# A change to a kernel

A Trainium2 kernel in raw Bass. Each change is traced through the code before it is run; then its result is given, and at the end why.

## The inputs

From the reference program:

~~~python
D_MODEL = 1024
BATCH = 1
SEQ = 256
DEPTH = 2
N_EVEN = (DEPTH + 1) // 2
N_ODD = DEPTH // 2
D_FF = 2816
N_MOD = 9
EPS = 1e-6
ATT_HEADS = 4
ATT_QK_DIM = 64
ATT_V_DIM = 2 * ATT_QK_DIM
QK_COLS = ATT_HEADS * 2 * ATT_QK_DIM
ATT_WIDTH = ATT_HEADS * ATT_V_DIM
Q_BLOCK = 128
POOL_WINDOWS = (2, 4, 8, 16)
POOL_GROUPS = len(POOL_WINDOWS)
POOL_WIDTH = D_MODEL // 2
POOL_GROUP_DIM = POOL_WIDTH // POOL_GROUPS
AB_IN_WIDTH = 2 * QK_COLS + ATT_WIDTH + POOL_WIDTH
MIX_WIDTH = ATT_WIDTH + POOL_WIDTH
CONV_WIDTH = D_MODEL
CONV_K = 3
DN_HEADS = 4
DN_HEAD_DIM = 128
DN_KEY_DIM = DN_HEADS * DN_HEAD_DIM
DN_VAL_DIM = DN_HEADS * DN_HEAD_DIM
DN_CONV = 4
DN_CHUNK = 64
CV_CHANNELS = 512
CV_KERNEL = 31
MLA_HEADS = 4
MLA_Q_LORA = 384
MLA_KV_LORA = 256
MLA_NOPE = 128
MLA_ROPE = 64
MLA_V = 128
ATTN_BLOCK = 128
ROPE_THETA = 10000.0
N_BRANCHES = 3
DEEPNORM_ALPHA = (2 * DEPTH) ** 0.25
DEEPNORM_BETA = (8 * DEPTH) ** -0.25
NORM_EPS = 1e-5
D_IN = sum(IN_SIZES)
def setup_inputs(seed=0):
    out = dict(first_inputs(seed))
    for name, value in second_inputs(seed + 1).items():
        if name != "x":
            out[name + "_2"] = value
    return out
def setup_inputs(seed=0):
    import zlib
    import numpy as np
    out = dict(_drawn_inputs(seed))
    spreads = {}
    factors = {'qk_norm_g': 3.956,
     'lambda_q1': 8.0,
     'lambda_q2': 2.885,
     'subln_g': 2.708,
     'b_gate_2': 8.0,
     'dn_a_log_2': 4.011,
     'dn_dt_bias_2': 3.927,
     'dn_norm_w_2': 8.0,
     'cv_glu_b_2': 8.0,
     'cv_dw_b_2': 8.0,
     'cv_ln_g_2': 8.0,
     'cv_ln_b_2': 8.0,
     'cv_b_pw2_2': 8.0,
     'mla_q_norm_w_2': 8.0,
     'mla_w_uq_2': 2.761,
     'mla_kv_norm_w_2': 8.0}
    for name, (base, spread) in spreads.items():
        noise = np.random.default_rng([zlib.crc32(name.encode()), seed]).standard_normal(out[name].shape)
        drawn = base * np.exp(spread * noise) if base else spread * noise
        out[name] = jnp.asarray(drawn.astype(out[name].dtype))
    for name, factor in factors.items():
        out[name] = (out[name] * factor).astype(out[name].dtype)
    return out
~~~

## The kernel

This version passes the check below. Parts that the changes do not touch are left out, as marked.

~~~python
import math
from contextlib import ExitStack
import concourse.bass as bass
from concourse import mybir
F32 = mybir.dt.float32
F32R = mybir.dt.float32r
BF16 = mybir.dt.bfloat16
I32 = mybir.dt.int32
ALU = mybir.AluOpType
ACT = mybir.ActivationFunctionType
AX = mybir.AxisListType.X
ds = bass.ds
P = 128
T = 256
TT = T // P
D = 1024
# ... lines 17 to 19 left out
RING = 3
CH = 2048
# ... lines 22 to 29 left out
FFN_CH = 2 + 3 * (PAIRS - 1)
# ... lines 31 to 47 left out
def block_kernel(nc, a, out):
    keep = ExitStack()
    with keep:
# ... lines 51 to 54 left out
        raw = [sb(f"raw{i}", [P, CH]) for i in range(RING)]
        w_hi = [sb(f"w_hi{i}", [P, CH], F32R) for i in range(RING)]
        w_lo = [sb(f"w_lo{i}", [P, CH], F32R) for i in range(RING)]
        xt = sb("xt", [P, TT, D])
# ... lines 59 to 62 left out
        work = sb("work", [P, KT, T])
        silu_g = sb("silu_g", [P, 2 * T])
        hid = sb("hid", [P, 2 * T])
        hid_hi = sb("hid_hi", [P, TT, 2, P], F32R)
        hid_lo = sb("hid_lo", [P, TT, 2, P], F32R)
        ident = sb("ident", [P, P])
        ones = sb("ones", [P, P])
        diag = sb("diag", [P, 16, P])
# ... lines 71 to 78 left out
        sq_sum = sb("sq_sum", [P, TT])
        n_moment = sb("n_moment", [P, TT])
        n_rstd = sb("n_rstd", [P, TT])
        spare = sb("spare", [P, 2, 2, T])
# ... lines 83 to 107 left out
        def flat(t):
            names = " ".join(f"d{i}" for i in range(len(t.shape) - 1))
            return t[:].rearrange(f"p {names} -> p ({names})") if len(t.shape) > 2 else t[:]
# ... lines 111 to 136 left out
        lam = carve(4)
# ... lines 138 to 142 left out
        v_tok = carve(TT, 512)
        u_tok = carve(TT, 512)
        band0 = carve(4, T)
        band1 = carve(4, P)
# ... lines 147 to 156 left out
        x_work = shaped(flat(work), (TT, D))
# ... lines 158 to 194 left out
        raw_d, d_hi, d_lo = flat(work), flat(y_hi), flat(y_lo)
# ... lines 196 to 199 left out
        ps = keep.enter_context(nc.psum_tensor("ps", [P, 8, 512], F32))
        landed = [sem(f"landed{i}") for i in range(RING)]
        hi_ready = sem("hi_ready")
        lo_ready = sem("lo_ready")
# ... lines 204 to 215 left out
        lam_exp = sem("lam_exp")
# ... lines 217 to 224 left out
        x_new = sem("x_new")
        squares = sem("squares")
        moments = sem("moments")
        rstd_ready = sem("rstd_ready")
# ... lines 229 to 243 left out
        evac = sem("evac")
        y_made = sem("y_made")
        y_hi_ready = sem("y_hi_ready")
        y_lo_ready = sem("y_lo_ready")
# ... lines 248 to 259 left out
        hd_rows = sem("hd_rows")
        hd_scaled = sem("hd_scaled")
        pooled = sem("pooled")
        pool_mm = sem("pool_mm")
        pool_sum = sem("pool_sum")
        pool_in = sem("pool_in")
        lam_done = sem("lam_done")
        lam_mm = sem("lam_mm")
# ... lines 268 to 320 left out
        A_MIX = (FFN_CH, 3 * FFN_CH + A0_CH)
# ... lines 322 to 324 left out
        def chunk_cols(n):
            if n == B_MIX + 3:
                return KT * KR_AB
            return 1024 if B_MIX + 13 <= n < B_MIX + 13 + B_LOW or B_MIX + 36 <= n < B_MIX + 38 else CH
        class Place:
# ... lines 330 to 332 left out
            def count(self, back=0):
                return 3 * self.turns + (self.n - back)
            def slot(self):
                return self.n % RING
            def turn(self):
                return self.turns + self.n // RING
        def bc(ap, shape):
            return ap.broadcast_to(list(shape))
# ... lines 341 to 361 left out
        def score_at(it, heads):
            if heads == 2:
                return ps[:, 6 + it % 2, :].rearrange("p (j n) -> p j n", j=2)
# ... lines 365 to 371 stand in the diff
            return 6 + 3 * l + j
        def at_half(c, t, half):
# ... lines 374 to 393 left out
        def _(sp):
            at = Place()
            def slot_free(wait):
                if wait and at.n >= RING:
                    sp.wait_ge(lo_ready, at.count(RING - 1))
                return at.slot()
            def load(src, kt, wait=True):
# ... lines 401 to 403 left out
                if kt > 1:
                    sp.dma_start(dst[:, kt // 2:kt, :], src[:, kt // 2:kt, :]).then_inc(landed[s], 16)
                    sp.dma_start(dst[:, 0:kt // 2, :], src[:, 0:kt // 2, :]).then_inc(landed[s], 16)
                else:
                    sp.dma_start(dst[:, :, 0:n // 2], src[:, :, 0:n // 2]).then_inc(landed[s], 16)
                    sp.dma_start(dst[:, :, n // 2:n], src[:, :, n // 2:n]).then_inc(landed[s], 16)
                at.n += 1
            def load_gu(wg, wu, start, half, wait=True):
# ... lines 412 to 414 left out
                sp.dma_start(dst[:, :, 0:256], cols_of(wg, start)[:, ks, :]).then_inc(landed[s], 16)
                sp.dma_start(dst[:, :, 256:512], cols_of(wu, start)[:, ks, :]).then_inc(landed[s], 16)
# ... lines 417 to 430 left out
            def ffn_rest(wg, wu, wd, c, gains=None):
                def pair(i):
# ... lines 433 to 457 left out
            def mix_a0():
                w = a["w_in_ab"][0]
                v_cols, u_cols = cols_of(w, 1024, 512), cols_of(w, 1536, 512)
                load(v_cols[:, 0:4, :], 4)
                load(v_cols[:, 4:8, :], 4)
                load(u_cols[:, 0:4, :], 4)
                for j in range(4):
                    load(cols_of(w, 256 * j), KT)
                load(u_cols[:, 4:8, :], 4)
                for j in (2, 3, 0, 1):
                    load(rows_of(a["w_out_ab"][0], j), 2)
# ... lines 469 to 482 left out
            def load_kr_ab(w):
                s = slot_free(True)
                dst = raw[s][:, 0:KT * KR_AB].rearrange("p (k n) -> p k n", k=KT)
                sp.dma_start(dst[:, :, 0:64], cols_of(w, C_KR, 64)).then_inc(landed[s], 16)
                sp.dma_start(dst[:, :, 64:KR_AB], cols_of(w, C_AB, 8)).then_inc(landed[s], 16)
# ... lines 488 to 491 left out
            rows = [(77, 85, a["c"].rearrange("o (t p) -> (o t) p", p=P)),
# ... lines 493 to 499 left out
            for t in range(TT):
                sp.dma_start(xt[:, t, :], a["x"][0, t * P:(t + 1) * P, :]).then_inc(x_in, 16)
# ... lines 502 to 553 left out
            for t in range(TT):
                sp.wait_ge(h_ready, at_half(border_b(1, 2), t, 1))
                sp.dma_start(out[0, t * P:(t + 1) * P, :], xt[:, t, :]).then_inc(stored, 16)
            sp.wait_ge(stored, 16 * TT)
        @block.gpsimd
        def _(pool):
# ... lines 560 to 727 left out
        def _(pe):
# ... lines 729 to 771 left out
            def to_model(h, lw, vh, vl, t, first, final):
                n = len(vh)
                for k in range(n):
                    for b in range(2):
                        cols = slice(512 * b, 512 * b + 512)
# ... lines 777 to 805 left out
            def ffn(f, c, src, src_next, grp=None, params=None):
# ... lines 807 to 811 left out
                def pair(i, first=False, with_gates=False):
# ... lines 813 to 903 left out
            def head_rows(call, n, bank):
# ... lines 905 to 908 left out
                last.then_inc(hd_rows, 1)
            def attention(item0, heads, score, v_tiles, first=None, fill=None, last_turn=None):
                ahead_of = 2 if heads == 2 else 3
                def scores(it):
                    if it >= ahead_of:
                        pe.wait_ge(at_probs, item0 + (it - ahead_of + 1))
                    b = it // HEADS
                    for j in range(heads):
                        score(it % HEADS, j, b, score_at(it, heads)[:, j, 0:P * (b + 1)])
                        last = pe.matmul(score_at(it, heads)[:, j, P * b:P * b + P], ident_b[:], cmask_b[:],
                                         start=False, stop=True, skip_group_check=True)
                    last.then_inc(at_scores, 1)
                def turn(it):
                    pe.wait_ge(at_weights, item0 + (it + 1))
                    for kt in range(it // HEADS + 1):
                        last = pe.transpose(ps[:, 2, kt * P:kt * P + P], weights[:, kt * P:kt * P + P], ident[:])
                    last.then_inc(at_turned, 1)
                def values(it):
                    h, b = it % HEADS, it // HEADS
                    pe.wait_ge(at_copied, item0 + (it + 1))
                    if heads == 2:
                        dst = ps[:, b, P * h:P * h + P]
                    else:
                        dst = ps[:, h // 2, T * (h % 2) + P * b:T * (h % 2) + P * b + P]
                    for kt in range(b + 1):
                        last = pe.matmul(dst, v_tiles[:, kt, h * P:h * P + P], turned[:, kt, :],
                                         start=(kt == 0), stop=(kt == b))
                    last.then_inc(at_out, 1)
                for it in range(ahead_of):
                    scores(it)
                if first:
                    first()
                for it in range(8):
                    if it == 7 and last_turn:
                        last_turn()
                    turn(it)
                    if it + ahead_of < 8:
                        scores(it + ahead_of)
                    if fill:
                        fill(it)
                    values(it)
# ... lines 950 to 954 left out
            pe.transpose(ps[:, 0, 256:328], b_rows[:, 1, :], ident[0:72, 0:72]).then_inc(rows_turned, 1)
# ... lines 956 to 964 left out
            for _ in range(6):
                pe.matmul(ps[:, 3, :], ident[:], flat(vpad)[:, 0:512], start=True, stop=True)
            first_sums(1)
            ffn(0, 0, xn, xn, 1)
            def mix_a0():
                def by_tokens(s, first_k, t, bank):
                    h = w_hi[s][:].rearrange("p (k n) -> p k n", k=4)
                    lw = w_lo[s][:].rearrange("p (k n) -> p k n", k=4)
                    xs = slice(t * P, t * P + P)
# ... lines 974 to 982 left out
                x_ready(1, 0, 1)
                by_tokens(slots[1], 4, 0, 0)
# ... lines 985 to 995 stand in the diff
                used(by_tokens(slots[1], 4, 1, 1))
                pe.wait_ge(lam_exp, 1)
# ... lines 998 to 1005 left out
                def root_rows(call, banks):
                    pe.wait_ge(hd_diag, call + 1)
                    for i in range(8):
                        last = pe.matmul(ps[:, banks[i // 4], (i % 4) * P:(i % 4) * P + P], bc_half[:, 8 * call + i, :],
                                         ident[:], start=True, stop=True)
                    last.then_inc(hd_rows, 1)
                for j in range(4):
                    pe.wait_ge(evac, j + 1)
                    cols_chunk(j % 2, x_hi, x_lo)
                    if j == 2:
                        pe.wait_ge(evac, 4)
                        head_squares(range(4))
                pe.wait_ge(evac, 6)
                head_squares(range(4, 8))
# ... lines 1020 to 1027 stand in the diff
                    elif h == 0:
                        pe.wait_ge(hd_scaled, 1)
                    if j == 0:
                        pe.matmul(dst, qk[0:QK_DIM, h, P * b:P * b + P], qk[0:QK_DIM, 4 + h, 0:P * (b + 1)], start=True,
                                  stop=False, skip_group_check=True)
# ... lines 1033 to 1064 stand in the diff
                        out_slots.append(take(1))
                        pe.wait_ge(y_lo_ready, 2)
                        out_rows(out_slots[1], (6, 7), 0)
                        half_rows(0)
                def half_sums(t):
                    pe.wait_ge(hd_sq, t + 1)
                    for h in range(HEADS):
                        last = pe.matmul(ps[:, t, h:h + 1], work[:, h, t * P:t * P + P], ones[:, 0:1], start=True, stop=True)
# ... lines 1073 to 1083 stand in the diff
                half_sums(1)
                s3 = take(2)
                out_rows(s3, (2, 3), 0, final=True).then_inc(acc_ready, 1)
# ... lines 1087 to 1092 left out
            def mix_a1():
                def turn(j, first):
                    if not first:
                        pe.wait_ge(c_copied, j)
                    cols_chunk(0, x_hi, x_lo)
                    if not first:
                        pe.wait_ge(cx_read, j)
                    cols_chunk(1, x_hi, x_lo)
                    if not first:
                        pe.wait_ge(y_made, j + 2)
                    cols_chunk(2, x_hi, x_lo)
                turn(0, True)
# ... lines 1105 to 1133 left out
            def mix_b(l):
                evac0 = call_e(l, 0)
                def proj(g, n=256, waits=None):
                    if g >= 3:
                        pe.wait_ge(evac, evac0 + (g - 2))
# ... lines 1139 to 1200 left out
                pe.wait_ge(evac, evac0 + 15)
                for h in range(2):
                    pe.matmul(ps[:, 2 + h, :], ident[:], emat[:, 4 * h:4 * h + 4, :], start=True, stop=True,
                              skip_group_check=True)
                pe.wait_ge(tok_done, l + 1)
                for h in range(2):
                    for i, cs in half(h):
                        last = pe.matmul(ps[:, 6 + h, cs], emat[:, i, :], ident[:], start=(i % 4 == 0), stop=True,
                                         skip_group_check=True)
                    last.then_inc(d_mm, 1)
                for s in range(1, LEVELS):
# ... lines 1212 to 1221 left out
                    if s + 1 < LEVELS:
                        for h in range(2):
                            parts_ready(h)
                            for i, cs in half(h):
                                last = pe.matmul(ps[:, 6 + h, cs], emat[:, i, :], tmat[:, i, :], start=False, stop=True,
                                                 skip_group_check=True)
                            last.then_inc(d_mm, 1)
                    for h in range(2):
                        if s + 1 == LEVELS:
                            parts_ready(h)
                        for i, cs in half(h):
                            last = pe.matmul(ps[:, 2 + h, cs], tmat[:, i, :], emat[:, i, :], start=False, stop=True,
                                             skip_group_check=True)
# ... lines 1235 to 1271 left out
                pe.wait_ge(hd_scaled, l + 3)
# ... lines 1273 to 1325 left out
                pe.wait_ge(evac, evac0 + 25)
                def score(h, j, b, dst):
                    pe.matmul(dst, q_nope[:, h, P * b:P * b + P], k_nope[:, h, 0:P * (b + 1)], start=True, stop=False,
                              skip_group_check=True)
                    pe.matmul(dst, q_rope[:, h, P * b:P * b + P], k_rope[:, 0:P * (b + 1)], start=False, stop=False,
                              skip_group_check=True)
                def first():
                    cols_chunk(7, x_hi, x_lo)
                def fill(it):
                    g, m = 26 + it // 2, it % 2
                    if it < 6:
                        if it == 0:
                            pe.wait_ge(cv_scaled, l * 2 + 2)
                        elif m == 0:
                            pe.wait_ge(evac, evac0 + (g - 1))
                        cols_chunk(3 if g % 2 == 0 else 7, x_hi, x_lo, ms=(m,))
                attention(l * 8 + 8, 1, score, v_mla, first, fill)
                pe.wait_ge(evac, evac0 + 29)
# ... lines 1344 to 1363 left out
                turn_x(border_b(l, 1), 0, xt)
                used(out_rows(slots[2], (6, 7), 1, final=True))
            with pe.Fori(0, 2) as l:
                at.turns = l * LAYER_TURNS
                at.n = B0
                def turn_params():
                    pe.wait_ge(lay_rows, l * (11 * 16) + 11 * 16)
                    pe.transpose(ps[:, 3, 256:380], rows3[:], ident[0:124, 0:124])
                    pe.transpose(ps[:, 3, 0:58], rows1[:], ident[0:58, 0:58])
                    pe.transpose(ps[:, 3, 128:176], rows2[:], ident[0:48, 0:48]).then_inc(lay_turned, 1)
                ffn(l * 2 + 4, 3 * l + 6, xt, xt, params=turn_params)
                pe.wait_ge(lay_cols, l + 1)
                mixer_start(border_b(l, 0), xt)
                mix_b(l)
                ffn(l * 2 + 5, border_b(l, 1), xt, xt)
        @block.scalar
        def _(act):
            f = nc.scalar.activation
# ... lines 1382 to 1392 stand in the diff
                    convert()
            def chunk_done(n):
                act.wait_ge(chunk_used, 3 * at.turns + (n + 1))
            def squared(c, t):
                if c:
                    act.wait_ge(x_new, 2 * (c - 1) + t + 1)
                f(x_work[:, t, :], xt[:, t, :], ACT.Square, accum_out=sq_sum[:, t:t + 1]).then_inc(squares, 1)
            def normed(c, t):
                act.wait_ge(rstd_ready, 2 * c + t + 1)
                for half in range(2):
                    cols = slice(512 * half, 512 * half + 512)
                    f(xn[:, t, cols], xt[:, t, cols], ACT.Copy, scale=n_rstd[:, t:t + 1]).then_inc(h_ready, 1)
# ... lines 1405 to 1415 left out
            def rounded_x(c, t):
                for half in range(2):
                    act.wait_ge(xt_done, at_half(c, t, half))
                    f(x_hi[:, 4 * half:4 * half + 4, t * P:t * P + P], turned_x(t, half), ACT.Copy).then_inc(x_hi_ready, 1)
            def ffn(f_no, b, back, front=None, back_next=None):
# ... lines 1421 to 1426 left out
                def hid_rounded(count, tiles):
                    act.wait_ge(hid_turned, f_no * 12 + count)
                    t0, n = tiles[0], len(tiles)
                    f(hid_hi[:, t0:t0 + n, :, :], ps[:, 2, 2 * P * t0:2 * P * (t0 + n)]
                      .rearrange("p (t k n) -> p t k n", t=n, k=2), ACT.Copy).then_inc(hid_hi_ready, 1)
# ... lines 1432 to 1450 left out
                f(d_hi, raw_d, ACT.Copy).then_inc(d_hi_ready, 1)
# ... lines 1452 to 1480 left out
            def attention(item0, heads, scale, between=None):
                exps(0, item0, heads, scale)
                exps(1, item0, heads, scale)
                for it in range(8):
                    act.wait_ge(at_turned, item0 + (it + 1))
                    if it >= 1:
                        act.wait_ge(at_out, item0 + it)
                    n = it // HEADS + 1
                    f(turned[:, 0:n, :], ps[:, 2, 0:n * P].rearrange("p (k n) -> p k n", k=n), ACT.Copy).then_inc(at_copied, 1)
                    if it + 2 < 8:
                        exps(it + 2, item0, heads, scale)
                    if between:
                        between(it)
                if heads == 1:
                    act.wait_ge(at_out, item0 + 8)
            def two_banks(b):
                return ps[:, b:b + 2, :].rearrange("p b (k n) -> p (b k) n", k=2)
            def y_round(count0, made, src, pair):
                act.wait_ge(y_made, made)
# ... lines 1500 to 1511 stand in the diff
                    src = ps[:, j % 2, :].rearrange("p (k n) -> p k n", k=2)
                    f(qk[:, 2 * j:2 * j + 2, :], src, ACT.Copy)
                    f(work[:, 2 * j:2 * j + 2, :], src, ACT.Square).then_inc(evac, 1)
                ahead(b + 10)
                chunk_done(b + 7)
                for t in range(TT):
                    f(u_tok[:, t, :], ps[:, 2 + t, :], ACT.Copy).then_inc(evac, 1)
                ahead(b + 11)
                def pool_out(i):
                    act.wait_ge(pool_mm, i // 2 + 1)
                    src = pooled_at(i)
                    col = a_cols[:, 49 + i:50 + i]
                    f(work[:, 4 + i, :], src, ACT.Copy, scale=col)
                    return f(y_hi[:, 4 + i, :], src, ACT.Copy, scale=col)
                def heads_out(t):
                    act.wait_ge(at_out, 4 * t + 4)
                    src = ps[:, t, :].rearrange("p (h n) -> p h n", h=HEADS)
                    f(heads_by_half[:, t, :, :], src, ACT.Copy)
                    f(work[:, 0:4, t * P:t * P + P], src, ACT.Square).then_inc(hd_sq, 1)
                def heads_round(t):
                    act.wait_ge(y_made, t + 1)
# ... lines 1533 to 1548 stand in the diff
                ahead(b + 12)
                heads_out(1)
                heads_round(1)
            def mix_a1(b):
                for j in range(4):
# ... lines 1554 to 1557 left out
                    f(c_sb[:], ps[:, 0, :].rearrange("p (k n) -> p k n", k=2), ACT.Copy).then_inc(c_copied, 1)
# ... lines 1559 to 1568 left out
                    ffn(f_no, A_FFN[f_no], lambda: modulated(c, 1), norm_front(c + 1), lambda: modulated(c + 1, 0))
                else:
                    ffn(f_no, A_FFN[f_no], lambda: modulated(c, 1), None, lambda: rounded_x(c + 1, 0))
# ... lines 1572 to 1581 stand in the diff
            for t in range(TT):
                squared(0, t)
            normed(0, 0)
# ... lines 1585 to 1589 left out
            ahead(A_MIX[0] + 3)
            modulated(1, 1)
            mix_a0(A_MIX[0])
            mixer_end(A_MIX[0] + 8, 2)
            a_ffn(1, 2)
            a_ffn(2, 3)
            ahead(A_MIX[1] + 3)
            modulated(4, 1)
            mix_a1(A_MIX[1])
            mixer_end(A_MIX[1] + 12, 5)
            a_ffn(3, 5)
            def mix_b(l):
# ... lines 1602 to 1607 left out
                def act_qkv(g):
                    act.wait_ge(conv_done, l * 6 + (g + 1))
                    pair = qkv[:, 2 * g:2 * g + 2, :]
# ... lines 1611 to 1615 left out
                def gate_out(g):
# ... lines 1617 to 1626 left out
                    last.then_inc(evac, 1)
                for g in range(6):
# ... lines 1629 to 1635 left out
                    last.then_inc(evac, 1)
                    act_qkv(g)
                    if g == 2:
# ... lines 1639 to 1641 left out
                        f(kr_ab, ps[0:KR_AB, 3, 0:T], ACT.Copy).then_inc(kr_out, 1)
# ... lines 1643 to 1646 left out
                    if g == 4:
# ... lines 1648 to 1650 left out
                        f(gl[:, 4, 0:4], head_par[:, 0, :], ACT.Exp).then_inc(ab_exp, 1)
                for g in (6, 7):
                    arrived(g)
                    f(z_act[:, 2 * (g - 6):2 * (g - 6) + 2, :], bank(g).rearrange("p (k n) -> p k n", k=2), ACT.Silu)\
                        .then_inc(evac, 1)
                for g in range(8, 12):
# ... lines 1657 to 1666 left out
                    last.then_inc(evac, 1)
# ... lines 1668 to 1674 left out
                def low_out(g):
                    arrived(g)
                    f(low[:, g - 12, :], bank(g)[:, 0:T], ACT.Copy).then_inc(evac, 1)
# ... lines 1678 to 1681 left out
                f(weights[:], low[:, 4, :], ACT.Square).then_inc(hd_sq, 1)
# ... lines 1683 to 1695 left out
                f(wt[:], ps[:, 6, :].rearrange("p (h n) -> p h n", n=P), ACT.Copy).then_inc(u_copied, 1)
# ... lines 1697 to 1699 left out
                f(work[:, 0:4, :], two_banks(6), ACT.Square).then_inc(hd_sq, 1)
# ... lines 1701 to 1706 left out
                f(q_rope[:], ps[0:64, 6:8, :].rearrange("p b (k n) -> p (b k) n", k=2), ACT.Copy).then_inc(mla_sb, 1)
# ... lines 1708 to 1710 left out
                f(k_nope[:], two_banks(6), ACT.Copy).then_inc(mla_sb, 1)
                gate_out(22)
                act.wait_ge(mla_mm, l * 3 + 3)
                f(v_mla[:], ps[:, 6:8, :], ACT.Copy).then_inc(mla_sb, 1)
                act.wait_ge(cv_dve, l + 1)
                act.wait_ge(cv_pool, l + 1)
                f(work[:, 4:8, :], conv[:], ACT.Square).then_inc(hd_sq, 1)
                gate_out(23)
                gate_out(24)
                for i in range(2):
# ... lines 1721 to 1725 left out
                    f(y_hi[:, 2 * i:2 * i + 2, :], work[:, 4 + 2 * i:6 + 2 * i, :], ACT.Copy).then_inc(y_hi_ready, 1)
# ... lines 1727 to 1732 left out
                for i in range(2):
                    src = ps[:, i, :].rearrange("p (k n) -> p k n", k=2)
                    f(work[:, 4 + 2 * i:6 + 2 * i, :], src, ACT.Copy)
                    f(y_hi[:, 4 + 2 * i:6 + 2 * i, :], src, ACT.Copy).then_inc(y_hi_ready, 1)
# ... lines 1737 to 1760 left out
        @block.vector
        def _(dve):
            v = nc.vector
# ... lines 1764 to 1773 stand in the diff
                    convert()
            def chunk_done(n):
                dve.wait_ge(chunk_used, 3 * at.turns + (n + 1))
            def lo_of(dst, whole, hi):
                return v.tensor_tensor(dst, whole, hi.bitcast(F32), ALU.subtract)
            def make_diag(n, done):
                v.tensor_tensor(diag[:, 0:n, :], bc(ident[:].unsqueeze(1), (P, n, P)),
                                bc(rstd[:, 0:n].unsqueeze(2), (P, n, P)), ALU.mult).then_inc(done, 1)
            def mean_moments(bank, n, eps, done):
# ... lines 1783 to 1786 left out
                v.tensor_tensor(small[:, 6:8], small[:, 0:2], small[:, 4:6], ALU.subtract)
# ... lines 1788 to 1793 left out
            def x_lo_a(c, t):
                ts = slice(t * P, t * P + P)
                for half in range(2):
                    ks = slice(4 * half, 4 * half + 4)
# ... lines 1798 to 1801 left out
            def x_lo_b(c, t):
                ts = slice(t * P, t * P + P)
                for half in range(2):
                    ks = slice(4 * half, 4 * half + 4)
# ... lines 1806 to 1813 stand in the diff
                else:
                    for half in range(2):
                        cols = slice(512 * half, 512 * half + 512)
                        v.tensor_tensor(xt[:, t, cols], xt[:, t, cols], xn[:, t, cols], ALU.add).then_inc(h_ready, 1)
            def square_moment(c, t):
                dve.wait_ge(squares, 2 * c + t + 1)
                v.tensor_scalar(n_moment[:, t:t + 1], sq_sum[:, t:t + 1], 1.0 / D, A_EPS, ALU.mult, ALU.add)\
                    .then_inc(moments, 1)
            def centred_x(n, t):
                v.scalar_tensor_tensor(out=xt[:, t, :], in0=xt[:, t, :], scalar=ALPHA, in1=acc(t),
                                       op0=ALU.mult, op1=ALU.add)
                dve.drain()
                for half in range(2):
                    v.bn_stats(parts[:, t, half, :], xt[:, t, 512 * half:512 * half + 512])
# ... lines 1828 to 1836 left out
            def scaled_x(n, t):
                dve.wait_ge(rstd_ready, 2 * n + (t + 1))
                for half in range(2):
                    cols = slice(512 * half, 512 * half + 512)
                    v.scalar_tensor_tensor(out=xt[:, t, cols], in0=x_work[:, t, cols], scalar=n_rstd[:, t:t + 1],
                                           in1=gain_shift[:, 1, cols], op0=ALU.mult, op1=ALU.add).then_inc(h_ready, 1)
            ada_at = [0]
            def ada_unit(grp, u):
                j, k = ordered_blocks(grp)[u // KT], u % KT
                slot, turn = landing(grp, u)
                dve.wait_ge(ada_landed[slot], turn * 16)
                ck = c_act[:, k:k + 1]
                if k == 0:
                    v.tensor_scalar(ada_acc[:, j, :], ada_raw[slot], ck, None, ALU.mult).then_inc(ada_used, 1)
# ... lines 1851 to 1874 left out
            def gate_rest(grp, n):
                j = gate_blocks(grp)[n // 2]
                g = (GROUPS[grp][0] + j) // 3
                cols = slice(512 * (n % 2), 512 * (n % 2) + 512)
# ... lines 1879 to 1899 left out
            def ffn(f_no, b, back, border, grp=None, params=None):
# ... lines 1901 to 1905 left out
                def hid_rest(count, tiles):
                    dve.wait_ge(hid_hi_ready, f_no * 12 + count)
                    t0, n = tiles[0], len(tiles)
                    lo_of(hid_lo[:, t0:t0 + n, :, :], ps[:, 2, 2 * P * t0:2 * P * (t0 + n)]
                          .rearrange("p (t k n) -> p t k n", t=n, k=2), hid_hi[:, t0:t0 + n, :, :]).then_inc(hid_lo_ready, 1)
                def pair(i, steps=(0, 0, 0, 0), gates=0):
# ... lines 1912 to 1945 left out
                else:
# ... lines 1947 to 1950 left out
                    for i in range(1, n):
                        count = (total - late) * i // (n - 1) - (total - late) * (i - 1) // (n - 1)
# ... lines 1953 to 1957 left out
                lo_of(d_lo, raw_d, d_hi).then_inc(d_lo_ready, 1)
# ... lines 1959 to 1971 left out
            def attention(item0, heads, scale, between=None):
                def largest(it):
                    n = P * (it // HEADS + 1)
                    dve.wait_ge(at_scores, item0 + (it + 1))
                    v.tensor_reduce(recips[:, it, 0:heads], score_at(it, heads)[:, :, 0:n], AX, ALU.max)
                    dve.drain()
                    v.tensor_scalar(negmax[:, it, 0:heads], recips[:, it, 0:heads], -scale, None, ALU.mult)\
                        .then_inc(at_max, 1)
                def weight(it):
                    n = P * (it // HEADS + 1)
                    par = it % 2
                    dve.wait_ge(at_probs, item0 + (it + 1))
                    v.reciprocal(recips[:, it, 0:heads], sums[:, it, 0:heads])
                    dve.drain()
                    if it >= 1:
                        dve.wait_ge(at_turned, item0 + it)
                    if heads == 1:
                        v.tensor_scalar(weights[:, 0:n], probs[:, par, 0, 0:n], recips[:, it, 0:1], None, ALU.mult)\
                            .then_inc(at_weights, 1)
                        return
                    v.tensor_scalar(weights[:, 0:n], probs[:, par, 1, 0:n], recips[:, it, 1:2], lam[:, 0:1],
                                    ALU.mult, ALU.mult)
                    dve.drain()
                    v.scalar_tensor_tensor(out=weights[:, 0:n], in0=probs[:, par, 0, 0:n], scalar=recips[:, it, 0:1],
                                           in1=weights[:, 0:n], op0=ALU.mult, op1=ALU.add).then_inc(at_weights, 1)
                ahead_of = 2 if heads == 2 else 3
                for it in range(ahead_of):
                    largest(it)
                if between:
                    between(-1)
                for it in range(8):
                    weight(it)
                    if 0 < it <= 8 - ahead_of:
                        largest(it + ahead_of - 1)
                    if between:
                        between(it)
            def y_rest(count, whole, pair):
                dve.wait_ge(y_hi_ready, count)
# ... lines 2010 to 2048 left out
            v.tensor_copy(quads[:, 32:P].rearrange("p (c n) -> p c n", n=32), bc(quads[:, 0:32].unsqueeze(1), (P, 3, 32)))
# ... lines 2050 to 2058 left out
            def border_a(c, f_no):
                def border(made, rest, n):
                    for t in range(TT):
                        dve.wait_ge(acc_ready, acc_count(c, t))
                        gated_x(c, t)
                        if t == 0:
                            square_moment(c, 0)
                            made()
# ... lines 2067 to 2075 stand in the diff
                dve.wait_ge(acc_ready, acc_count(6, 0))
                gated_x(6, 0)
                made()
                rest()
                x_lo_b(6, 0)
# ... lines 2081 to 2097 stand in the diff
            def mix_a0(b):
                def root_diag(call):
                    head_scales(call, 4 + call, 16, 1.0 / QK_DIM, A_EPS)
                    v.tensor_copy(bc_half[:, 8 * call:8 * call + 8, :].rearrange("p i (s n) -> p (i s) n", s=2),
                                  bc(rstd[:, 0:16].unsqueeze(2), (P, 16, 64))).then_inc(hd_diag, 1)
                ahead(b + 8)
                root_diag(0)
                ahead(b + 9)
                dve.wait_ge(lam_exp, 1)
                v.tensor_tensor(lam[:, 3:4], lam[:, 2:3], lam[:, 1:2], ALU.subtract)
# ... lines 2108 to 2133 stand in the diff
                    scaled(work[:, 0:4, t * P:t * P + P], heads_by_half[:, t, :, :], sub_gain[:, 0:1],
                           ps[:, t, :].rearrange("p (h n) -> p h n", h=HEADS)).then_inc(y_made, 1)
                def heads_rest(t):
                    ts = slice(t * P, t * P + P)
# ... lines 2138 to 2144 stand in the diff
                        heads_moment(0)
                    elif it == 6:
                        heads_diag(0)
                    elif it == 7:
                        heads_scaled(0)
                        heads_rest(0)
                attention(0, 2, QK_DIM ** -0.5, between)
# ... lines 2152 to 2159 stand in the diff
                v.tensor_copy(angle, pos_i)
                dve.drain()
                v.tensor_scalar(angle, angle, inv_freq[:, 2:3], None, ALU.mult)
# ... lines 2163 to 2179 left out
            def mix_a1(b):
                for j in range(4):
# ... lines 2182 to 2207 left out
                    if j == 2:
                        rope_angles()
                    elif j == 3:
# ... lines 2211 to 2218 stand in the diff
            x_lo_a(4, 1)
            mix_a1(A_MIX[1])
            mixer_end(A_MIX[1] + 12, 5)
            a_ffn(3, 5, 4)
            def mix_b(l):
                n0 = B_MIX
                def evacuated(g):
                    dve.wait_ge(evac, call_e(l, g + 1))
# ... lines 2227 to 2302 left out
                dve.wait_ge(hd_rows, call_h(l, 0) + 1)
# ... lines 2304 to 2308 left out
                v.tensor_copy(diag[:, 8:16, :], bc(gl[:, 10, :].unsqueeze(2), (P, 8, P))).then_inc(g_ready, 1)
# ... lines 2310 to 2342 left out
                v.tensor_tensor(emat[:], bmat[:], bc(ident[:].unsqueeze(1), (P, 8, P)), ALU.add).then_inc(e_first, 1)
# ... lines 2344 to 2385 left out
                dve.wait_ge(hd_rows, call_h(l, 1) + 1)
# ... lines 2387 to 2390 left out
                last.then_inc(hd_scaled, 1)
# ... lines 2392 to 2395 left out
                dve.wait_ge(hd_rows, call_h(l, 2) + 1)
# ... lines 2397 to 2435 left out
                for i in range(2):
                    pair = conv[:, 2 * i:2 * i + 2, :]
# ... lines 2438 to 2535 left out
~~~

## The check

Each version is built for the chip and then run in the instruction-level simulator with its race detector on. The run must end, and the outputs must be finite and agree with the reference within bounds. A version can fail by a data race, a semaphore race, a deadlock, NaN or inf, wrong values, a read of memory that it has not written, or a refusal by the build. The simulator fills memory that was never written with NaN and refuses most reads of bytes that still belong to an earlier tile.

## Change 1, to the kernel above

~~~diff
--- before.py
+++ after.py
@@ -365,7 +365,7 @@
             bank = 4 + it % 3
             return ps[:, bank:bank + 1, 0:T]
         def pooled_at(i):
-            return ps[:, 3, T * (i % 2):T * (i % 2) + T]
+            return ps[:, 3 + i // 2, T * (i % 2):T * (i % 2) + T]
         def border_b(l, j):
             return 7 + 3 * l + j
         def call_n(l, j):
@@ -985,11 +985,11 @@
                 turn_x(1, 1, xn)
                 slots.append(take(2))
                 by_tokens(slots[2], 0, 0, 2)
-                for _ in range(8):
-                    pe.matmul(ps[:, 1, :], hid_hi[:, 1, 0, :], d_hi[:, 0:512], start=True, stop=True)
                 pe.wait_ge(lam_done, 1)
                 pe.wait_ge(mod_ready, mod_group(1) + 1)
                 pe.matmul(ps[:, 3, 400:402], ones[0:64, :], lam_prod[:], start=True, stop=True).then_inc(lam_mm, 1)
+                for _ in range(4):
+                    pe.matmul(ps[:, 1, :], hid_hi[:, 1, 0, :], d_hi[:, 0:512], start=True, stop=True)
                 x_ready(1, 1, 0)
                 used(by_tokens(slots[0], 0, 1, 1))
                 x_ready(1, 1, 1)
@@ -1020,8 +1020,8 @@
                 s = take()
                 by_tokens(s, 4, 0, 2)
                 root_rows(0, (6, 4))
+                root_rows(1, (7, 5))
                 used(by_tokens(s, 4, 1, 3))
-                root_rows(1, (7, 5))
                 def score(h, j, b, dst):
                     if h >= 2:
                         pe.wait_ge(hd_scaled, 2)
@@ -1033,32 +1033,30 @@
                     else:
                         pe.matmul(dst, qk[:, h, P * b:P * b + P], k_second[:, h, 0:P * (b + 1)], start=True,
                                   stop=False, skip_group_check=True)
+                def pool_sums():
+                    pe.wait_ge(pooled, 1)
+                    pe.wait_ge(evac, 8)
+                    pe.wait_ge(hd_scaled, 2)
+                    for i in range(4):
+                        dst = ps[:, 4 + i // 2, T * (i % 2):T * (i % 2) + T]
+                        pe.matmul(dst, u_tok[:, 0, i * P:i * P + P], band0[:, i, :], start=True, stop=False,
+                                  skip_group_check=True)
+                        last = pe.matmul(dst[:, P:T], u_tok[:, 1, i * P:i * P + P], band1[:, i, :], start=False,
+                                         stop=True, skip_group_check=True)
+                    last.then_inc(pool_sum, 1)
                 def pool_products(pair):
                     for i in (2 * pair, 2 * pair + 1):
                         last = pe.matmul(pooled_at(i), pool_w[:, i, :], pool_d[:, i, :], start=True, stop=True)
                     last.then_inc(pool_mm, 1)
                 out_slots = []
                 def fill(it):
-                    if it == 0:
-                        pe.wait_ge(pooled, 1)
-                        pe.wait_ge(evac, 8)
-                        pe.wait_ge(hd_scaled, 2)
-                        for i in range(4):
-                            dst = ps[:, 4 + i // 2, T * (i % 2):T * (i % 2) + T]
-                            pe.matmul(dst, u_tok[:, 0, i * P:i * P + P], band0[:, i, :], start=True, stop=False,
-                                      skip_group_check=True)
-                            last = pe.matmul(dst[:, P:T], u_tok[:, 1, i * P:i * P + P], band1[:, i, :], start=False,
-                                             stop=True, skip_group_check=True)
-                        last.then_inc(pool_sum, 1)
-                    elif it == 2:
+                    if it in (1, 2):
                         pe.wait_ge(pool_in, 1)
-                        pool_products(0)
-                    elif it == 4:
-                        pe.wait_ge(y_hi_ready, 1)
-                        pool_products(1)
+                        pool_products(it - 1)
                     elif it == 5:
                         out_slots.append(take())
                         pe.wait_ge(y_lo_ready, 1)
+                        pe.wait_ge(y_hi_ready, 2)
                         out_rows(out_slots[0], (4, 5), 0, first=True)
                         half_sums(0)
                     elif it == 6:
@@ -1073,11 +1071,11 @@
                     last.then_inc(hd_stats, 1)
                 def half_rows(t):
                     pe.wait_ge(hd_diag, t + 3)
-                    pe.matmul(ps[:, t, :], ones[:], diag[:, 4 * t:4 * t + 4, :], start=True, stop=True).then_inc(hd_rows, 1)
+                    pe.matmul(ps[:, t, :], ones[:], diag[:, 8 + 4 * t:12 + 4 * t, :], start=True, stop=True).then_inc(hd_rows, 1)
                 def last_turn():
                     pe.wait_ge(at_probs, 8)
                     used(out_rows(out_slots[0], (4, 5), 1, first=True))
-                attention(0, 2, score, v_tok, None, fill, last_turn)
+                attention(0, 2, score, v_tok, pool_sums, fill, last_turn)
                 s1, s2 = out_slots[1], take(1)
                 pe.wait_ge(y_lo_ready, 3)
                 out_rows(s2, (0, 1), 0)
@@ -1382,11 +1380,22 @@
             at = Place()
             limit = [A_CHUNKS + EARLY]
             def convert():
-                s, n = at.slot(), chunk_cols(at.n)
-                act.wait_ge(landed[s], 32 * (at.turn() + 1))
+                chunk_here()
+                round_of(slice(0, chunk_cols(at.n))).then_inc(hi_ready, 1)
+                at.n += 1
+            def chunk_here():
+                act.wait_ge(landed[at.slot()], 32 * (at.turn() + 1))
                 if at.n >= RING:
                     act.wait_ge(chunk_used, at.count(RING - 1))
-                f(w_hi[s][:, 0:n], raw[s][:, 0:n], ACT.Copy).then_inc(hi_ready, 1)
+            def round_of(cols):
+                s = at.slot()
+                return f(w_hi[s][:, cols], raw[s][:, cols], ACT.Copy)
+            def first_half():
+                chunk_here()
+                round_of(slice(0, chunk_cols(at.n) // 2))
+            def second_half():
+                n = chunk_cols(at.n)
+                round_of(slice(n // 2, n)).then_inc(hi_ready, 1)
                 at.n += 1
             def ahead(n):
                 while at.n < min(n, limit[0]):
@@ -1500,12 +1509,12 @@
                 f(y_hi[:, 2 * pair:2 * pair + 2, :], src[:, 2 * pair:2 * pair + 2, :], ACT.Copy)\
                     .then_inc(y_hi_ready, 1)
             def mix_a0(b):
+                act.wait_ge(lam_mm, 1)
+                f(lam[:, 1:3], ps[:, 3, 400:402], ACT.Exp).then_inc(lam_exp, 1)
                 ahead(b + 4)
                 chunk_done(b + 1)
                 for t in range(TT):
                     f(v_tok[:, t, :], ps[:, t, :], ACT.Copy).then_inc(evac, 1)
-                act.wait_ge(lam_mm, 1)
-                f(lam[:, 1:3], ps[:, 3, 400:402], ACT.Exp).then_inc(lam_exp, 1)
                 for j in range(4):
                     ahead(b + j + 6)
                     chunk_done(b + j + 3)
@@ -1533,16 +1542,15 @@
                     ts = slice(t * P, t * P + P)
                     f(y_hi[:, 0:4, ts], work[:, 0:4, ts], ACT.Copy).then_inc(y_hi_ready, 1)
                 def between(it):
-                    if it == 1:
+                    if it == 0:
                         act.wait_ge(pool_sum, 1)
                         f(pool_d.rearrange("p (b k) n -> p b (k n)", k=2), ps[:, 4:6, :], ACT.Copy).then_inc(pool_in, 1)
-                    elif it == 3:
-                        pool_out(0)
-                        pool_out(1).then_inc(y_hi_ready, 1)
-                    elif it == 4:
-                        heads_out(0)
-                        pool_out(2)
-                        pool_out(3).then_inc(y_hi_ready, 1)
+                    elif it < 5:
+                        if it == 4:
+                            heads_out(0)
+                        last = pool_out(it - 1)
+                        if it % 2 == 0:
+                            last.then_inc(y_hi_ready, 1)
                     elif it == 6:
                         heads_round(0)
                 attention(0, 2, QK_DIM ** -0.5, between)
@@ -1572,10 +1580,11 @@
             def mixer_end(e, c):
                 ahead(e + 4)
                 squared(c, 0)
+                first_half()
                 normed(c, 0)
-                ahead(e + 5)
+                second_half()
                 modulated(c, 0)
-                ahead(e + 6)
+                ahead(e + 7)
                 squared(c, 1)
                 normed(c, 1)
             act.wait_ge(x_in, 16 * TT)
@@ -1764,10 +1773,18 @@
             at = Place()
             limit = [A_CHUNKS + EARLY]
             def convert():
-                s, n = at.slot(), chunk_cols(at.n)
                 dve.wait_ge(hi_ready, at.count() + 1)
-                v.tensor_tensor(w_lo[s][:, 0:n], raw[s][:, 0:n], w_hi[s][:, 0:n].bitcast(F32), ALU.subtract)\
-                    .then_inc(lo_ready, 1)
+                rest_of(slice(0, chunk_cols(at.n))).then_inc(lo_ready, 1)
+                at.n += 1
+            def rest_of(cols):
+                s = at.slot()
+                return v.tensor_tensor(w_lo[s][:, cols], raw[s][:, cols], w_hi[s][:, cols].bitcast(F32), ALU.subtract)
+            def first_half():
+                dve.wait_ge(hi_ready, at.count() + 1)
+                rest_of(slice(0, chunk_cols(at.n) // 2))
+            def second_half():
+                n = chunk_cols(at.n)
+                rest_of(slice(n // 2, n)).then_inc(lo_ready, 1)
                 at.n += 1
             def ahead(n):
                 while at.n < min(n, limit[0]):
@@ -1806,8 +1823,10 @@
                     dve.wait_ge(x_hi_ready, at_half(c - 6, t, half))
                     lo_of(x_lo[:, ks, ts], ps[:, 4 + 2 * t + half, :].rearrange("p (k n) -> p k n", k=4), x_hi[:, ks, ts])\
                         .then_inc(x_lo_ready, 1)
-            def gated_x(c, t):
+            def gated_x(c, t, meanwhile=None):
                 v.tensor_tensor(xn[:, t, :], acc(t), gate_row[:, (c - 1) % GATES, :], ALU.mult)
+                if meanwhile:
+                    meanwhile()
                 dve.drain()
                 if c < 6:
                     v.tensor_tensor(xt[:, t, :], xt[:, t, :], xn[:, t, :], ALU.add).then_inc(x_new, 1)
@@ -2067,9 +2086,13 @@
                             ahead(n + 1)
                             rest()
                             x_lo_a(c, 0)
+                            if c == 1:
+                                ahead(n + 2)
                         else:
-                            ahead(n + 2)
+                            first_half()
                             square_moment(c, 1)
+                            dve.wait_ge(rstd_ready, 2 * c + 2)
+                            second_half()
                 return border
             def border_6(made, rest, n):
                 ahead(n + 1)
@@ -2081,17 +2104,22 @@
                 ahead(n + 2)
                 dve.wait_ge(acc_ready, acc_count(6, 1))
                 gated_x(6, 1)
-            def mixer_end(e, c):
+            def mixer_end(e, c, rows=None, rest=None):
                 ahead(e + 4)
                 dve.wait_ge(acc_ready, acc_count(c, 0))
-                gated_x(c, 0)
+                gated_x(c, 0, rows)
+                if rest:
+                    rest()
                 square_moment(c, 0)
+                dve.wait_ge(rstd_ready, 2 * c + 1)
                 ahead(e + 5)
                 x_lo_a(c, 0)
-                ahead(e + 6)
                 chunk_done(e + 3)
                 gated_x(c, 1)
+                first_half()
                 square_moment(c, 1)
+                dve.wait_ge(rstd_ready, 2 * c + 2)
+                second_half()
             def a_ffn(f_no, c, grp):
                 ffn(f_no, A_FFN[f_no], lambda: x_lo_a(c, 1), border_a(c + 1, f_no) if c < 5 else border_6, grp)
             a_ffn(0, 0, 1)
@@ -2108,26 +2136,25 @@
                 dve.drain()
                 v.tensor_scalar(lam[:, 0:1], lam[:, 3:4], -LAM_INIT, None, ALU.add)
                 root_diag(1)
-                ahead(b + 10)
                 def scaled(dst, src, gain, rows):
                     return v.scalar_tensor_tensor(out=dst, in0=src, scalar=gain, in1=rows, op0=ALU.mult, op1=ALU.mult)
-                dve.wait_ge(hd_rows, 1)
-                for pair in range(2):
+                def heads_ready(pair):
                     q, k = slice(2 * pair, 2 * pair + 2), slice(2 * pair + 4, 2 * pair + 6)
                     rows_q = ps[:, 6 - 2 * pair, :].rearrange("p (k n) -> p k n", k=2)
                     rows_k = ps[:, 7 - 2 * pair, :].rearrange("p (k n) -> p k n", k=2)
+                    dve.wait_ge(hd_rows, 1)
                     scaled(qk[:, q, :], qk[:, q, :], qk_gain[:, 0:1], rows_q)
-                    if pair == 0:
-                        dve.wait_ge(hd_rows, 2)
+                    dve.wait_ge(hd_rows, 2)
                     lower, upper = slice(0, QK_DIM), slice(QK_DIM, P)
                     scaled(qk[lower, k, :], qk[lower, k, :], qk_gain[lower, 1:2], rows_k[lower])
                     scaled(k_second[upper, q, :], qk[upper, k, :], qk_gain[upper, 1:2], rows_k[upper]).then_inc(hd_scaled, 1)
-                ahead(b + 11)
+                for pair in range(2):
+                    heads_ready(pair)
                 def heads_moment(t):
                     head_scales_begin(2 + t, t, 4, 1.0 / P, A_EPS)
                 def heads_diag(t):
                     dve.wait_ge(hd_rstd, t + 3)
-                    v.tensor_tensor(diag[:, 4 * t:4 * t + 4, :], bc(ident[:].unsqueeze(1), (P, 4, P)),
+                    v.tensor_tensor(diag[:, 8 + 4 * t:12 + 4 * t, :], bc(ident[:].unsqueeze(1), (P, 4, P)),
                                     bc(rstd[:, 0:4].unsqueeze(2), (P, 4, P)), ALU.mult).then_inc(hd_diag, 1)
                 def heads_scaled(t):
                     dve.wait_ge(hd_rows, t + 3)
@@ -2138,7 +2165,9 @@
                     dve.wait_ge(y_hi_ready, t + 3)
                     lo_of(y_lo[:, 0:4, ts], work[:, 0:4, ts], y_hi[:, 0:4, ts]).then_inc(y_lo_ready, 1)
                 def between(it):
-                    if it == 4:
+                    if it in (0, 1):
+                        ahead(b + 10 + it)
+                    elif it == 3:
                         y_rest(1, work, 2)
                     elif it == 5:
                         y_rest(2, work, 3)
@@ -2152,8 +2181,7 @@
                 ahead(b + 12)
                 heads_moment(1)
                 heads_diag(1)
-                heads_scaled(1)
-                heads_rest(1)
+                return lambda: heads_scaled(1), lambda: heads_rest(1)
             def rope_angles():
                 dve.wait_ge(rope_pow, 1)
                 dve.wait_ge(rope_in, 16)
@@ -2211,8 +2239,8 @@
                         rope_cosines()
             ahead(A_MIX[0] + 3)
             x_lo_a(1, 1)
-            mix_a0(A_MIX[0])
-            mixer_end(A_MIX[0] + 8, 2)
+            rows, rest = mix_a0(A_MIX[0])
+            mixer_end(A_MIX[0] + 8, 2, rows, rest)
             a_ffn(1, 2, 2)
             a_ffn(2, 3, 3)
             ahead(A_MIX[1] + 3)
~~~

### Trace

1. The hunks, in order:
 - `pooled_at`: bank 3 becomes banks 3 and 4.
 - PE start of `mix_a0`: `lam_mm` goes before the filler matmuls (now 4) into bank 1.
 - PE: `root_rows(1)` goes before the last `by_tokens` (bank 3).
 - PE: pool sums become `pool_sums`, run as `first`; products run at fill 1 and 2; fill 5 gains `y_hi_ready` 2.
 - PE `half_rows` and DVE `heads_diag`: `diag` 8:16.
 - Act `convert` split into halves; `lam_exp` at the start of `mix_a0`; `between` reordered; `mixer_end` uses half conversions.
 - DVE `convert` split; `gated_x` takes `meanwhile`; `border_a` and `mixer_end` reordered; `heads_ready`; `ahead(b+10)` and `ahead(b+11)` moved into `between`.
 - DVE `mix_a0` returns `heads_scaled(1)` and `heads_rest(1)`, which `mixer_end` runs as `rows` and `rest`.

2. Pool banks. Does `pool_products(1)` in bank 4 hit a live sum? It follows `pe.wait_ge(pool_in, 1)`, incremented by the Act copy that reads `ps[:, 4:6, :]`, so the sums are consumed. Products 0 and 1 lie in bank 3, whose `u_tok` reads ended at `evac` 8, awaited in `pool_sums`. Products 2 and 3 are read by `pool_out(2)` and `pool_out(3)` at trips 3 and 4. `y_hi_ready` is incremented at it=2 (value 1) and it=4 (value 2). If the first `out_rows` writes bank 4 at fill 5, the added `pe.wait_ge(y_hi_ready, 2)` precedes it.

3. Could the earlier pool work deadlock? `pool_sums` follows scores 0 and 1 and needs `evac` 8, which Act gives before its attention, and `hd_scaled` 2, which DVE gives before its attention. Act `between(0)` follows `exps(2)`, which needs `largest(2)`, run by DVE after `weight(1)`; that needs `at_turned` 1 and `at_probs` 2, both already available. PE `scores(2)` precedes fill(0). Fill(1) then meets `pool_in`. At fill(5), `y_hi_ready` 2 needs Act trip 4: `at_turned` 5, `at_out` 4 and `exps(6)`. DVE `largest(6)` follows `weight(5)`, which needs `at_probs` 6 and `at_turned` 5; `scores(6)` was issued in PE trip 4. The chain ends.

4. Lambda. Act now waits `lam_mm` before `ahead(b+4)`. PE issues `lam_mm` after the slot 2 matmuls; Act has already done `ahead(A_MIX[0] + 3)` and `modulated(1, 1)`. No wait of PE before `lam_mm` is shown to need Act's later work. The read of bank 3 ends before `pe.wait_ge(lam_exp, 1)` lets later writes of bank 3 through.

5. `root_rows(1)` earlier. It waits `hd_diag` 2, from DVE `root_diag(1)`, whose `ahead(b + 9)` converts chunk b+8. That needs `chunk_used` of b+5, released in the column loop. The release of b+7, now later, is needed by chunk b+10 only, which Act converts at `ahead(b + 11)`. DVE asks for b+9 and b+10 at trips 0 and 1, with Act already past both. No cycle.

6. Half conversions. Act `first_half` waits for landing and use, and `second_half` increments `hi_ready` once; DVE likewise with `lo_ready`. One increment per chunk remains, and `at.n` moves once. The halves 0:n/2 and n/2:n cover the chunk.

7. DVE `mixer_end(e=b+8, c=2, rows, rest)`. The order is: `ahead(b+12)`, already done; wait `acc_ready` for t=0; write `xn[:, 0, :]`; `rows()`, that is `heads_scaled(1)`; drain; `xt` add `.then_inc(x_new, 1)`; then `rest()`, that is `heads_rest(1)`. Is `acc_ready` reachable? PE issues `half_sums(1)` and then `out_rows(s3, (2, 3), 0, final=True).then_inc(acc_ready, 1)`, which takes a chunk that DVE converted at `ahead(b + 12)`. It is reachable by the printed lines; `half_rows(1)` and the t=1 rows stand in left-out lines.

8. What does `heads_rest(1)` read? It waits `y_hi_ready` 4 and runs `lo_of(y_lo[:, 0:4, ts], work[:, 0:4, ts], y_hi[:, 0:4, ts])` with ts = 128:256. So it reads `work[:, 0:4, 128:256]`, after `x_new` has been incremented.

9. Who may write `work` then? `x_work = shaped(flat(work), (TT, D))`. `work` has 8 * 256 = 2048 elements per partition, so `x_work[:, 0, :]` is flat 0:1024, which is `work[:, 0:4, :]` in full. Act `squared(2, 0)` waits `x_new` at 2*(2-1)+0+1 = 3 and writes `x_work[:, 0, :]`. `x_new` stood at 2 after c=1 and becomes 3 at the add in `gated_x(2, 0, rows)`, before `rest()`.

10. Does another wait order the two? Act's path is `heads_round(1)`, which brings `y_hi_ready` to 4; `ahead(e + 4)`, which is b+12 and already done; then `squared(2, 0)` with only the `x_new` wait. It waits for nothing that `heads_rest(1)` increments: `y_lo_ready` is awaited by PE. DVE's later increments come after `rest()` but Act does not wait for them before its Square. DVE and Act are independent engines with semaphores as the only tie, as the Trainium skill's architecture page states. So DVE reads `work[:, 0:4, 128:256]` while Act may overwrite it. In the earlier version `heads_rest(1)` came in `mix_a0`, ahead of the `x_new` increment on the same queue, followed by `gated_x` with its drain.

11. Does `heads_scaled(1)` have the same fault? It runs before the drain and the `x_new` increment, so its write of `work` precedes Act's Square. The fault is in `rest` alone. The `diag` range 8:16 lies within its 16 tiles, and both sides use the same slice.

12. The remaining DVE edits add `rstd_ready` waits. For c=2, t=0 the value is 5, reached from `moments`, which `square_moment` increments beforehand; no cycle is visible. In `border_a` the half conversion follows `gated_x` and closes with one `lo_ready`.

13. The pool banks and chunk counts close by their waits. What remains is the unordered pair in steps 8 to 10, present on every schedule: Act's Square over `work[:, 0:4, :]` against DVE's `lo_of` read of it. A data race is forecast, reported by the detector before any wrong value is compared.

Verdict before the run: it fails with a data race (chance of passing: 5 in 100).

### Result

The version failed with a data race.

~~~text
RaceCondition: Single-core race (core 0)
WRITE(work) without proper synchronization with prior op READ(work) which is DVE instruction #274, but this WRITE is only synchronized with DVE instructions through #273.
Prior Instruction I-10666 : DVE TensorTensor wait:S[y_hi_ready]>=4 out=[dt.float32r@y_lo_set+128:[[2048, 128], [256, 4], [1, 128]]] in=[dt.float32@work_set+128:[[2048, 128], [256, 4], [1, 128]], dt.float32@y_hi_set+128:[[2048, 128], [256, 4], [1, 128]]] op=AluOpType.subtract  update:S[y_lo_ready]++1
Current Instruction I-8691 : ACT Activation wait:S[x_new]>=3 out=[dt.float32@work_set:[[2048, 128], [1, 1024]], dt.float32@sq_sum_set:[[2, 128], [1, 1]]] in=[dt.float32@xt_set:[[2048, 128], [1, 1024]], 0, 1, 0] func=ActivationFunctionType.Square  update:S[squares]++1
~~~

## Trying a fix

Steps 8 to 10 found it: DVE #274 is the `lo_of` of `heads_rest(1)`, while the Square's `x_new` >= 3 covers only #273. A repair must place that read before the increment; the `meanwhile` of `gated_x` does so and keeps the overlap.

~~~diff
--- before.py
+++ after.py
@@ -2105,10 +2105,8 @@
                 dve.wait_ge(acc_ready, acc_count(6, 1))
                 gated_x(6, 1)
-            def mixer_end(e, c, rows=None, rest=None):
+            def mixer_end(e, c, meanwhile=None):
                 ahead(e + 4)
                 dve.wait_ge(acc_ready, acc_count(c, 0))
-                gated_x(c, 0, rows)
-                if rest:
-                    rest()
+                gated_x(c, 0, meanwhile)
                 square_moment(c, 0)
                 dve.wait_ge(rstd_ready, 2 * c + 1)
@@ -2182,5 +2180,8 @@
                 heads_moment(1)
                 heads_diag(1)
-                return lambda: heads_scaled(1), lambda: heads_rest(1)
+                def last_heads():
+                    heads_scaled(1)
+                    heads_rest(1)
+                return last_heads
             def rope_angles():
                 dve.wait_ge(rope_pow, 1)
@@ -2240,6 +2241,6 @@
             ahead(A_MIX[0] + 3)
             x_lo_a(1, 1)
-            rows, rest = mix_a0(A_MIX[0])
-            mixer_end(A_MIX[0] + 8, 2, rows, rest)
+            last_heads = mix_a0(A_MIX[0])
+            mixer_end(A_MIX[0] + 8, 2, last_heads)
             a_ffn(1, 2, 2)
             a_ffn(2, 3, 3)
~~~

`heads_rest(1)` now precedes the drain and the add that raises `x_new` to 3, so the Square is ordered after its read. Its `y_hi_ready` 4 comes from `heads_round(1)`, which needs `y_made` 2 from `heads_scaled(1)` and nothing from `x_new`, so no cycle appears. All counts stay. The remaining risk is a second race in the later half conversions, or in left-out lines, that this stop concealed; passing is more likely than not. Chance of passing: 82 in 100.

The patched version passed the check.

The run confirms that the order of `heads_rest(1)` was the fault and shows no second one; the patched version was not run on a chip. It cures the fault: the read and the drain come before the add that raises `x_new`. "Keeps the overlap" is too broad: `heads_rest(1)` no longer runs beside the Square, which now waits for it; the product into `xn` still comes ahead of `heads_scaled(1)`. "A repair must place that read before the increment" is too strict: a wait of the scalar engine, ahead of its Square, for the `y_lo_ready` increment of `heads_rest(1)` would order the pair as well; that was not tried. The printed lines show no further place to mend.

## Why change 1 failed

The rule, from the message and the code: a write must be ordered after another engine's last read of the bytes, by waiting, directly or through other waits, on an increment made by that read or ordered after it. Before the change, `heads_rest(1)` stood in `mix_a0`, ahead of the `xt` add on the same queue, with the drain of `gated_x` between them, so the add's increment covered it.

On a chip the engines run independently and synchronise only through semaphores (the Trainium skill's architecture page), so `y_lo` could be computed from squares. Harm is possible; not run.

The trace in hindsight. The forecast was right and by the real cause; steps 8 to 10 decide it and hold. One word of step 5 is false: the release of b+7 is not needed by chunk b+10 "only". The scalar engine's `chunk_done(b + 7)`, ahead of the `u_tok` copies that bring `evac` to 8, waits for it too; `root_rows(1)` is not shown to need those copies, so the step's "No cycle" stands. Steps 2 and 7 rested in part on left-out lines (the bank of `out_rows`, the t=1 rows). The patched version keeps the pool, `lam_mm`, `diag` and half-conversion edits, so the doubts of steps 2 to 6 and 12 are settled for the simulator only.

To carry over. When a read is moved past the increment that another engine waits on, check which aliases of the buffer read (here `x_work` over `work`) that engine writes after that wait, and whether any other wait orders the write after the read.
